# A change to a kernel

A Trainium2 kernel in raw Bass. Each change is traced through the code before it is run; then its result is given, and at the end why.

## The inputs

From the reference program:

~~~python
D_MODEL = 1024
BATCH = 1
SEQ = 1024
DEPTH = 1
N_MEM = 256
HEAD_DIM = 64
MIX_WIDTH = D_MODEL
NSA_HEADS = (MIX_WIDTH // 2) // HEAD_DIM
NSA_KV_GROUPS = 2
NSA_HPG = NSA_HEADS // NSA_KV_GROUPS
NSA_WIDTH = NSA_HEADS * HEAD_DIM
NSA_KV_WIDTH = NSA_KV_GROUPS * HEAD_DIM
CMP_BLOCK = 32
CMP_STRIDE = 16
CMP_HIDDEN = 2 * HEAD_DIM
SEL_BLOCK = 64
SEL_TOPK = 8
WINDOW = 512
Q_BLOCK = 128
RET_HEADS = (MIX_WIDTH - NSA_WIDTH) // HEAD_DIM
RET_WIDTH = RET_HEADS * HEAD_DIM
RET_CHUNK = 128
ROPE_BASE = 10000.0
PROJ_WIDTH = NSA_WIDTH + 6 * NSA_KV_WIDTH + 3 * NSA_HEADS + 4 * RET_WIDTH
PROJ_SPLIT_POINTS = (NSA_WIDTH, NSA_WIDTH + 6 * NSA_KV_WIDTH,
                     NSA_WIDTH + 6 * NSA_KV_WIDTH + 3 * NSA_HEADS)
MEM_HEADS = 4
MEM_WIDTH = MEM_HEADS * HEAD_DIM
N_GROUPS = 4
EXPERTS_PER_GROUP = 8
N_EXPERTS = N_GROUPS * EXPERTS_PER_GROUP
TOP_K_IN_GROUP = 2
EXPERT_FF = D_MODEL // 4
MOE_BLOCK = 128
EPS = 1e-6
NEG_INF = -1e30
FORCE_SCORE = 1e9
~~~

The reference program's inputs, by name, type and shape:

~~~text
x: float32 [1, 1024, 1024]
mem: float32 [1, 256, 1024]
mix_norm: float32 [1, 1024]
w_in: float32 [1, 1024, 3352]
nsa_q_norm: float32 [1, 64]
nsa_kcmp_norm: float32 [1, 64]
nsa_ksel_norm: float32 [1, 64]
nsa_kwin_norm: float32 [1, 64]
cmp_pos_k: float32 [1, 32, 64]
cmp_pos_v: float32 [1, 32, 64]
cmp_k_w1: float32 [1, 2048, 128]
cmp_k_w2: float32 [1, 128, 64]
cmp_v_w1: float32 [1, 2048, 128]
cmp_v_w2: float32 [1, 128, 64]
nsa_out_norm: float32 [1, 512]
ret_out_norm: float32 [1, 512]
w_out: float32 [1, 1024, 1024]
mem_x_norm: float32 [1, 1024]
mem_kv_norm: float32 [1, 1024]
mem_wq: float32 [1, 1024, 256]
mem_wkv: float32 [1, 1024, 512]
mem_q_norm: float32 [1, 64]
mem_k_norm: float32 [1, 64]
mem_wo: float32 [1, 256, 1024]
ffn_norm: float32 [1, 1024]
router_group_w: float32 [1, 1024, 4]
router_group_b: float32 [1, 4]
router_expert_w: float32 [1, 4, 1024, 8]
router_expert_b: float32 [1, 4, 8]
exp_w_gate: float32 [1, 32, 1024, 256]
exp_w_up: float32 [1, 32, 1024, 256]
exp_w_down: float32 [1, 32, 256, 1024]
~~~

## The kernel

This version passes the check below. Parts that the changes do not touch are left out, as marked.

~~~python
from contextlib import ExitStack
import numpy as np
import concourse.bass as bass
from concourse import mybir
F32 = mybir.dt.float32
F32R = mybir.dt.float32r
BF16 = mybir.dt.bfloat16
I32 = mybir.dt.int32
ALU = mybir.AluOpType
ACT = mybir.ActivationFunctionType
AX = mybir.AxisListType
P = 128
# ... lines 13 to 16 left out
HD = 64
# ... lines 18 to 28 left out
NE = 32
EG = 8
FF = 256
MAXI = 48
SLOTS = 4
STEPS = 3
ROUNDS = NE // SLOTS - 1
BASE = 4 + STEPS * ROUNDS
# ... lines 37 to 53 left out
LATE, NLATE = pack([("before", 128), ("ones", 128), ("iota", 128), ("thr", 16), ("tie", 32), ("free", 32), ("first", 32), ("left", 32), ("nth", 32), ("pref8", 8),
# ... lines 55 to 77 left out
def phase_project(nc, m, io):
    with ExitStack() as st:
# ... lines 80 to 125 left out
        with nc.Block() as block:
# ... lines 127 to 171 left out
            def _(act):
# ... lines 173 to 188 left out
                def keep_q(i):
# ... lines 190 to 196 left out
                    nc.scalar.activation(m.kcvcT[:, :, bass.ts(i, P)],
# ... lines 198 to 204 left out
                def body(i, last):
                    act.wait_ge(s["xrs"], i + 1)
                    evac(i, RQ)
                    if i:
                        keep_q(i - 1)
                    evac(i, RK)
                    if not last:
                        square(i + 1)
                        if i + 2 < NT:
                            load_x(i + 2)
                    if i:
                        keep_k(i - 1)
                    evac(i, RV)
                    act.wait_ge(s["turned"], 5 * i + 1)
                    nc.scalar.activation(rqT[:], tp[1][:].rearrange("p (k q) -> p k q", k=4),
                                         ACT.Copy).then_inc(s["evac"], 1)
                    evac(i, Q)
                    act.wait_ge(s["turned"], 5 * i + 2)
                    nc.scalar.activation(rkT[:], tp[0][:].rearrange("p (k q) -> p k q", k=4),
                                         ACT.Copy).then_inc(s["evac"], 1)
                    evac(i, KV1)
                    evac(i, KV2)
                    evac(i, RG)
                    act.wait_ge(s["raw"], 7 * i + 7)
                    nc.scalar.activation(m.gate[:, bass.ts(i, 24)], raw[:, KV2, 256:280], ACT.Sigmoid)
                    if i:
                        act.wait_ge(s["oout"], 16 * i)
                    nc.scalar.activation(sg[:], raw[:, RG, :], ACT.Sigmoid).then_inc(s["sig"], 1)
# ... lines 233 to 235 left out
                for i in range(NT):
                    body(i, i == NT - 1)
# ... lines 238 to 240 left out
            def _(pool):
# ... lines 242 to 250 left out
                def split(i):
                    pool.wait_ge(s["evac"], 5 * i + 5)
                    for b, t in enumerate((m.ksT, m.kwT)):
                        nc.gpsimd.tensor_copy(t[:, :, bass.ts(i, P)], kt[:, b]).then_inc(s["split"], 1)
                        pool.wait_ge(s["split"], 4 * i + 2 * b + 1)
                        nc.gpsimd.tensor_tensor(t[HD:P, :, bass.ts(i, P)], kt[HD:P, b], t[HD:P, :, bass.ts(i, P)],
                                                ALU.subtract).then_inc(s["split"], 1)
                        pool.wait_ge(s["split"], 4 * i + 2 * b + 2)
                def body(i, last):
                    if not last:
                        scale_x(i + 1)
                    if i:
                        split(i - 1)
                    pool.wait_ge(s["raw"], 7 * i + 6)
                    nc.gpsimd.tensor_copy(m.vs[:, bass.ts(i, P)], raw[:, KV1, 384:512])
                    nc.gpsimd.tensor_copy(m.vw[:, bass.ts(i, P)], raw[:, KV2, 128:256])
                    pool.wait_ge(s["ms"], i + 1)
                    nc.gpsimd.tensor_tensor(pw[:], stat[:], m.mhalf[:, 0:12], ALU.pow).then_inc(s["rs"], 1)
                    if not last:
                        root_x(i + 1)
                    pool.wait_ge(s["yms"], i + 1)
                    nc.gpsimd.tensor_tensor(ypw[:], ystat[:, 0:8], m.mhalf[:, 0:8], ALU.pow).then_inc(s["yrs"], 1)
# ... lines 273 to 279 left out
                for i in range(NT):
                    body(i, i == NT - 1)
                split(NT - 1)
            @block.vector
            def _(dve):
# ... lines 285 to 298 left out
                def body(i, last):
# ... lines 300 to 365 left out
                for i in range(NT):
                    body(i, i == NT - 1)
            @block.tensor
            def _(pe):
# ... lines 370 to 397 left out
                def body(i):
                    if i:
                        pe.wait_ge(s["scaled"], i + 2)
                    project(i, RQ)
                    if i:
                        turn_q(i - 1)
                    project(i, RK)
                    if i:
                        turn_k(i - 1)
                    project(i, RV)
                    if i == 0:
                        pe.wait_ge(s["const_in"], 32)
                    pe.wait_ge(s["roped"], 2 * i + 1)
                    if i:
                        pe.wait_ge(s["evac"], 5 * i - 1)
                    turn(1, [rq[:, k * P:(k + 1) * P] for k in range(4)])
                    project(i, Q)
                    pe.wait_ge(s["roped"], 2 * i + 2)
                    if i:
                        pe.wait_ge(s["evac"], 5 * i)
                    turn(0, [rk[:, k * P:(k + 1) * P] for k in range(4)])
                    project(i, KV1)
                    pe.wait_ge(s["evac"], 5 * i + 2)
                    for h in range(NH):
                        r = slice(HD * (h % 2), HD * (h % 2) + HD)
                        last = nc.tensor.matmul(inn[h % 2][:, (h // 2) * P:(h // 2 + 1) * P], rkT[r, h // 2, :],
                                                rqT[r, h // 2, :], start=True, stop=True)
                        if h >= 6:
                            last.then_inc(s["inner"], 1)
                    pe.wait_ge(s["raw"], 7 * i + 3)
                    for a in range(4):
                        last = nc.tensor.matmul(sp_[:, a * P:(a + 1) * P], rk[:, a * P:(a + 1) * P],
                                                raw[:, RV, a * P:(a + 1) * P], start=True, stop=True)
                    last.then_inc(s["upd"], 1)
                    project(i, KV2)
                    pe.wait_ge(s["masked"], 2 * i + 2)
                    project(i, RG)
                    pe.wait_ge(s["ready2"], i + 1)
                    for a in range(4):
                        nc.tensor.matmul(yp[:, a * P:(a + 1) * P], rqT[:, a, :], state[:, a, :], start=True,
                                         stop=False)
                        for h in (2 * a, 2 * a + 1):
                            last = nc.tensor.matmul(yp[:, h * HD:(h + 1) * HD], inT[:, h, :],
                                                    raw[:, RV, h * HD:(h + 1) * HD], start=False, stop=h % 2 == 1)
                    last.then_inc(s["y"], 1)
                for i in range(NT):
                    body(i)
# ... lines 445 to 650 left out
def load_gateup(eng, m, io, e, slot):
    eng.dma_start(m.slots[slot][:, 0:GATEUP], io["w_exp"][e][:, 0:GATEUP]).then_inc(m.w_sem[slot], 16)
def load_down(eng, m, io, e, slot):
    eng.dma_start(m.slots[slot][:, GATEUP:], io["w_exp"][e][:, GATEUP:]).then_inc(m.down_sem[slot], 16)
def load_expert(eng, m, io, e, slot):
    load_gateup(eng, m, io, e, slot)
    load_down(eng, m, io, e, slot)
# ... lines 658 to 825 left out
def phase_attend(nc, m, io):
    units = list(attention_units())
    before = list(m.taken)
    with ExitStack() as st:
# ... lines 830 to 855 left out
        with nc.Block() as block:
# ... lines 857 to 982 left out
            def _(dve):
# ... lines 984 to 1001 left out
                STEPS = 6
                def finish(i, step):
# ... lines 1004 to 1009 left out
                    elif step == 2:
# ... lines 1011 to 1014 left out
                    elif step == 3:
                        done(nc.vector.tensor_tensor(t2[:], t1[:], t1[:], ALU.mult))
                    elif step == 4:
# ... lines 1018 to 1020 left out
                    elif step == 5:
# ... lines 1022 to 1032 left out
                for u in range(U + 3 + STEPS):
# ... lines 1034 to 1040 left out
                    elif i >= 1 and since <= STEPS:
# ... lines 1042 to 1045 left out
def phase_mix(nc, m, io, out):
# ... lines 1047 to 1052 left out
    with ExitStack() as st:
# ... lines 1054 to 1063 left out
        big, e8, key, km = [sb("x" + n, [P, c]) for n, c in (("big", NE), ("e8", EG), ("key", EG), ("km", 1))]
# ... lines 1065 to 1080 left out
        with nc.Block() as block:
            @block.sync
            def _(sp):
                def load(t):
                    if t >= 2:
                        sp.wait_ge(s["turned"], use["A", t - 2] + 2)
                    sp.dma_start(o[t % 2][:], ocv[t]).then_inc(o_in[t % 2], 16)
                    sp.dma_start(m.x1[:, t, :], xv[t]).then_inc(o_in[t % 2], 16)
                load(0)
# ... lines 1090 to 1094 left out
                for step in range(1, len(steps)):
                    if step < NT:
                        load(step)
# ... lines 1098 to 1112 left out
            def _(pe):
# ... lines 1114 to 1136 left out
                def product(X, t):
# ... lines 1138 to 1147 left out
                    elif X == "B":
# ... lines 1149 to 1154 left out
                    elif X == "F":
# ... lines 1156 to 1161 left out
                    elif X == "C":
# ... lines 1163 to 1168 left out
                    elif X == "D":
# ... lines 1170 to 1186 left out
            def _(act):
# ... lines 1188 to 1199 left out
                def work(X, t):
# ... lines 1201 to 1203 left out
                    elif X == "E":
                        act.wait_ge(s["x2"], 2 * t + 2)
                        nc.scalar.activation(junk[:], m.x1[:, t, :], ACT.Square, accum_out=ssE[:]).then_inc(s["sqE"], 1)
                    elif X == "B":
                        act.wait_ge(s["mmB"], t + 1)
                        nc.scalar.activation(qraw[:], qb[:, 0:256], ACT.Copy).then_inc(s["qraw"], 1)
                    elif X == "C":
# ... lines 1211 to 1242 left out
            def _(dve):
# ... lines 1244 to 1267 left out
                def work(X, t):
# ... lines 1269 to 1279 left out
                    elif X == "B":
# ... lines 1281 to 1289 left out
                    elif X == "C":
# ... lines 1291 to 1295 left out
                    elif X == "D":
# ... lines 1297 to 1301 left out
                    elif X == "E":
# ... lines 1303 to 1313 left out
                    elif X == "F":
# ... lines 1315 to 1329 left out
def phase_route(nc, m, io):
    with ExitStack() as st:
# ... lines 1332 to 1335 left out
        hot = sb("rhot", [P, 2, NT, NE])
        both = sb("rboth", [P, NT, NE])
        place, prod = sb("rplace", [P, NT, NE]), sb("rprod", [P, 2, NT, NE])
        cnt, key, rank, pairs, item_of, cap, here, more, over, ovst, ones = [
            sb("r" + n, [P, NE]) for n in "cnt key rank pairs itemof cap here more over ovst one".split()]
        versus = sb("rversus", [P, NE, NE])
        cmp_ = sb("rcmp", [P, NE, 7])
# ... lines 1343 to 1351 left out
        with nc.Block() as block:
# ... lines 1353 to 1363 left out
            def _(pe):
# ... lines 1365 to 1367 left out
                nc.tensor.matmul(pp[:, 0:256], m.c("before"), rows, start=True, stop=False)
                for t in range(NT - 1):
                    last = nc.tensor.matmul(pp[:, NE * (t + 1):256], m.c("ones"),
                                            bc(both[:, t, :].unsqueeze(1), [P, NT - 1 - t, NE]),
# ... lines 1372 to 1382 left out
            def _(dve):
# ... lines 1384 to 1394 left out
                v, nth, second, side, ovend = m.pair, m.nth, m.second, m.side, m.ovend
                dve.wait_ge(s["counted"], 1)
                done(red(cnt[:], tot[:, 0:256].rearrange("p (t e) -> p e t", t=NT), AX.X, ALU.add))
                done(stt(key[:], cnt[:], float(NE), m.c("tie"), ALU.mult, ALU.add))
                done(tt(versus[:], bc(key[:].unsqueeze(1), [P, NE, NE]), bc(key[:].unsqueeze(2), [P, NE, NE]),
# ... lines 1400 to 1403 left out
                done(tt(nth[:], v[:], m.c("left"), ALU.mult))
                done(tt(nth[:], nth[:], pairs[:], ALU.subtract))
                done(tt(nth[:], nth[:], m.c("nth"), ALU.add))
                done(ts(second[:], nth[:], 6.5, None, ALU.is_gt))
                done(ts(side[:], second[:], -2.0, 1.0, ALU.mult, ALU.add))
                done(tt(side[:], side[:], v[:], ALU.mult))
                done(stt(item_of[:], nth[:], float(STEPS), side[:], ALU.mult, ALU.add))
# ... lines 1411 to 1417 left out
                done(stt(more[:], v[:], 64.0, cnt[:], ALU.mult, ALU.add))
                thr = m.c("thr")[:, 1:8]
                done(tt(cmp_[:], bc(more[:].unsqueeze(2), [P, NE, 7]), bc(thr.unsqueeze(1), [P, NE, 7]), ALU.is_gt))
# ... lines 1421 to 1423 left out
                done(stt(more[:], ovst[:], 2.0, v[:], ALU.mult, ALU.add))
                done(ts(more[:], more[:], 64.0, float(P * (BASE - 1)), ALU.mult, ALU.add))
                done(tt(more[:], more[:], here[:], ALU.subtract))
                dve.wait_ge(s["placed"], 1)
                every = lambda t: bc(t[:].unsqueeze(1), [P, NT, NE])
                pos = pp[:, 0:256].rearrange("p (t e) -> p t e", t=NT)
                done(tt(place[:], pos, every(cap), ALU.is_ge))
                done(tt(place[:], place[:], every(more), ALU.mult))
                done(tt(place[:], place[:], every(here), ALU.add))
                done(tt(place[:], place[:], pos, ALU.add))
                done(tt(prod[:], hot[:], bc(place[:].unsqueeze(1), [P, 2, NT, NE]), ALU.mult))
# ... lines 1435 to 1437 left out
                done(ts(item[:], item[:], -float(3 << 22), None, ALU.add))
                done(stt(row[:], item[:], -float(P), at[:], ALU.mult, ALU.add))
                done(tt(hits[:], bc(m.c("item").unsqueeze(1), [P, 2 * NT, MAXI]),
                        bc(flat(item).unsqueeze(2), [P, 2 * NT, MAXI]), ALU.is_equal))
                tt(ihot[:, :, 0], hits[:], bc(m.c("place").unsqueeze(2), [P, 2 * NT, MAXI]),
                   ALU.mult).then_inc(s["ihot"], 1)
                tt(ihot[:, :, 1], hits[:], bc(m.c("tile").unsqueeze(2), [P, 2 * NT, MAXI]),
                   ALU.mult).then_inc(s["ihot"], 1)
                for b in range(2 * NT // PART):
                    c = slice(b * PART, (b + 1) * PART)
                    tt(rhot[:, c], bc(m.c("iota").unsqueeze(1), [P, PART, P]),
                       bc(flat(row)[:, c].unsqueeze(2), [P, PART, P]), ALU.is_equal).then_inc(s["rhot"], 1)
                done(nc.vector.memset(m.rows[:], NONE))
                done(ts(m.rounds[:], ovend[:, NE - 1:NE], float(ROUNDS - 1), None, ALU.add))
                dve.wait_ge(s["mapped"], 1)
                done(nc.vector.tensor_copy(small[:, 0:MAXI], rm[:, 0:MAXI]))
                done(nc.vector.scalar_tensor_tensor(tok[:], rm[:, MAXI:2 * MAXI], float(P), small[:, 0:MAXI], ALU.mult,
                                                    ALU.add))
                done(ts(small[:, 0:MAXI], tok[:], 0.0, float(NONE + 1), ALU.is_equal, ALU.mult))
                done(nc.vector.scalar_tensor_tensor(tok[:], tok[:], -1.0, small[:, 0:MAXI], ALU.add, ALU.add))
                done(nc.vector.tensor_copy(m.rows[:, 0:BASE], tok[:, 0:BASE]))
                done(nc.vector.tensor_copy(spread(m.rows), tok[:, BASE:MAXI]))
def spread(t):
    n = MAXI - BASE
    return t[:, BASE:BASE + STEPS * n].rearrange("p (o j) -> p o j", j=STEPS)[:, :, 1]
def phase_experts(nc, m, io, out):
    with ExitStack() as st:
        sem = phase_semaphores(nc, m)
        sb = lambda n, s, d=F32: st.enter_context(nc.sbuf_tensor(n, s, d))
        ps = lambda n, w=512: st.enter_context(nc.psum_tensor(n, [P, w], F32))
        idx, to = [[sb(f"e{n}{j}", [P, 1], I32) for j in range(STEPS)] for n in ("idx", "to")]
        mark, omark, ymark, bmark, zero = [sb(n, [P, 1], I32) for n in "emark eomark eymark ebmark ezero".split()]
        xg, y = m.xg, m.y
        xT = sb("exT", [P, KT, P])
        sg, h = sb("esg", [P, FF]), sb("eh", [P, FF])
        hT = sb("ehT", [P, 2, P])
        whot = sb("ewh", [P, 2 * NT, 3, MAXI], BF16)
        gw, rec = [sb("e" + n, [P, NT]) for n in ("gw", "rec")]
        wts, left = [sb("e" + n, [P, 2, NT]) for n in ("wts", "left")]
        part = [sb(f"epart{j}", [P, 2, NT], BF16) for j in range(3)]
        maps, wrow = sb("emaps", [P, 3, MAXI]), sb("ewrow", [P, 4 + STEPS * TURNS_MAX])
        lane, versus, listed = sb("elane", [P, NE]), sb("eversus", [P, NE, NE]), sb("elisted", [P, NE])
        most, full = sb("emost", [P, 5]), sb("efull", [P, 1], I32)
        tp = [ps("etp0"), ps("etp1")]
        gu, th = ps("egu"), ps("eth")
        yp = [ps("eyp0"), ps("eyp1")]
        wm = ps("ewm")
        s = {n: sem("e_" + n) for n in (
            "idx turned xT0 xT1 gated silu h hturned hT down y mark omark ymark bmark chain whot weighed cleared to "
            "listed").split()}
        got, kept, back = [[sem(f"e_{n}{j}") for j in range(STEPS)] for n in ("got", "kept", "back")]
        rows_out = out.rearrange("b s d -> (b s) d")
        PRE = [1, 1, 2]
        def nth(b, j):
            return j if b is None else STEPS * b + 4 + j
        def buf(b, j):
            return (j + 2) % STEPS if b is None else j
        def used(b, j):
            return (2 if j == 3 else 1) if b is None else b + PRE[j] + 1
        def after(b, j):
            if b is None:
                return (None, j + 1) if j < 3 else (0, 0)
            return (b, j + 1) if j < STEPS - 1 else (b + 1, 0)
        def slots(b, j):
            return (j,) if b is None else ((0,), (1, 2), (3,))[j]
        def lanes(b, j):
            n = len(slots(b, j))
            return [(slot, slice(i * P // n, (i + 1) * P // n)) for i, slot in enumerate(slots(b, j))]
        def last_of(eng):
            return eng.value_load(m.rounds[0:1, 0:1], min_val=ROUNDS - 1, max_val=TURNS_MAX - 1)
        def over_items(eng, body):
            last = last_of(eng)
            for j in range(4):
                body(None, j)
            with eng.Fori(0, last + 1) as b:
                for j in range(STEPS):
                    body(b, j)
            return last
        with nc.Block() as block:
            @block.sync
# ... lines 1518 to 1547 stand in the diff
                def row_of(b, j):
                    return m.rows[:, bass.ds(nth(b, j), 1)]
                def gather(b, j):
                    n, k = nth(b, j), buf(b, j)
                    if b is not None or j == 3:
                        pool.wait_ge(s["turned"], 2 * n - 4)
                    if b is not None or j:
                        pool.wait_ge(s["mark"], n)
                    nc.gpsimd.tensor_copy(idx[k][:], row_of(b, j)).then_inc(s["idx"], 1)
                    pool.wait_ge(s["idx"], n + 1)
                    nc.gpsimd.tensor_tensor(mark[:], idx[k][:], idx[k][:], ALU.add).then_inc(s["mark"], 1)
                    nc.gpsimd.indirect_dma_start(xg[k][:], None, m.h_d, bass.IndirectOffsetOnAxis(idx[k][:], 0),
                                                 bounds_check=S - 1, oob_is_err=False).then_inc(got[k], 16)
                def bring(b, j, adjacent=None):
                    n, k = nth(b, j), buf(b, j)
                    if b is not None or j >= 2:
                        two_ago = (k + 1) % STEPS
                        pool.wait_ge(kept[two_ago], 16 if b is None else 16 * (b + (1, 2, 2)[j]))
                    if adjacent is not None:
                        pool.wait_ge(kept[2], 16 * b + 16 + adjacent)
                    if b is not None or j:
                        pool.wait_ge(s["omark"], n)
                    nc.gpsimd.tensor_tensor(omark[:], zero[:], zero[:], ALU.add).then_inc(s["omark"], 1)
                    nc.gpsimd.tensor_copy(to[k][:], row_of(b, j)).then_inc(s["to"], 1)
                    pool.wait_ge(s["to"], n + 1)
                    nc.gpsimd.tensor_tensor(bmark[:], to[k][:], to[k][:], ALU.add).then_inc(s["bmark"], 1)
                    nc.gpsimd.indirect_dma_start(y[k][:], None, rows_out, bass.IndirectOffsetOnAxis(to[k][:], 0),
                                                 bounds_check=S - 1, oob_is_err=False).then_inc(back[k], 16)
                def add(b, j):
                    n, k = nth(b, j), buf(b, j)
                    pool.wait_ge(s["y"], n + 1)
                    pool.wait_ge(s["bmark"], n + 1)
                    if b is not None or j:
                        pool.wait_ge(s["ymark"], n)
                    nc.gpsimd.tensor_tensor(ymark[:], zero[:], zero[:], ALU.add).then_inc(s["ymark"], 1)
                    nc.gpsimd.indirect_dma_start(rows_out, bass.IndirectOffsetOnAxis(to[k][:], 0), y[k][:], None,
                                                 bounds_check=S - 1, oob_is_err=False).then_inc(kept[k], 16)
                pool.wait_ge(s["cleared"], 1)
                gather(None, 0)
                gather(None, 1)
                bring(None, 0)
                gather(None, 2)
                for j in range(3):
                    gather(*((None, 3) if j == 0 else (0, j - 1)))
                    bring(None, j + 1)
                    add(None, j)
                gather(0, 2)
                add(None, 3)
                pool.wait_ge(s["listed"], 1)
                whole = pool.value_load(full[0:1, 0:1], min_val=0, max_val=16)
                bring(0, 0)
                with pool.Fori(0, last) as b:
                    gather(b + 1, 0)
                    bring(b, 1)
                    add(b, 0)
                    gather(b + 1, 1)
                    bring(b, 2)
                    add(b, 1)
                    gather(b + 1, 2)
                    add(b, 2)
                    bring(b + 1, 0, whole)
                gather(last + 1, 0)
                bring(last, 1)
                add(last, 0)
                bring(last, 2)
                add(last, 1)
                add(last, 2)
                for j in range(STEPS):
                    pool.wait_ge(got[j], 16 * (last + PRE[j] + (2 if j == 0 else 1)))
                    pool.wait_ge(kept[j], 16 * (last + PRE[j] + 1))
            @block.tensor
            def _(pe):
                def turn_x(b, j):
                    k = buf(b, j)
                    pe.wait_ge(got[k], 16 * used(b, j))
                    for half in range(2):
                        for c in range(4):
                            last = nc.tensor.transpose(tp[half][:, c * P:(c + 1) * P],
                                                       xg[k][:, (4 * half + c) * P:(4 * half + c + 1) * P],
                                                       m.c("ident"))
                        last.then_inc(s["turned"], 1)
                def gates(b, j):
                    n = nth(b, j)
                    pe.wait_ge(s["xT0"], n + 1)
                    pe.wait_ge(s["xT1"], n + 1)
                    for slot, _ in lanes(b, j):
                        pe.wait_ge(m.w_sem[slot], 16 if b is None else 16 * b + 32)
                    for c in range(KT):
                        for slot, r in lanes(b, j):
                            last = nc.tensor.matmul(gu[r, :], xT[:, c, r], m.gateup[slot][:, c, :], start=c == 0,
                                                    stop=c == KT - 1)
                    last.then_inc(s["gated"], 1)
                def down(b, j, n):
                    pe.wait_ge(s["hT"], n + 1)
                    for slot, _ in lanes(b, j):
                        pe.wait_ge(m.down_sem[slot], 16 if b is None else 16 * b + 32)
                    if b is not None or j:
                        pe.wait_ge(s["y"], n)
                    for half in range(2):
                        for c in range(2):
                            for slot, r in lanes(b, j):
                                last = nc.tensor.matmul(yp[half][r, :], hT[:, c, r],
                                                        m.down[slot][:, c, 512 * half:512 * half + 512],
                                                        start=c == 0, stop=c == 1)
                    last.then_inc(s["down"], 1)
                def turn_h(b, j):
                    pe.wait_ge(s["h"], nth(b, j) + 1)
                    for c in range(2):
                        last = nc.tensor.transpose(th[:, c * P:(c + 1) * P], h[:, c * P:(c + 1) * P], m.c("ident"))
                    last.then_inc(s["hturned"], 1)
                def weigh():
                    pe.wait_ge(s["whot"], 3)
                    for n in range(2 * NT):
                        last = nc.tensor.matmul(wm[:, 0:3 * MAXI], m.rhot[:, n, :],
                                                whot[:, n].rearrange("p a i -> p (a i)"), start=n == 0,
                                                stop=n == 2 * NT - 1)
                    last.then_inc(s["weighed"], 1)
                def body(b, j):
                    gates(b, j)
                    if b is None and j == 0:
                        weigh()
                    turn_x(*after(b, j))
                    if b is None and j:
                        down(None, j - 1, j - 1)
                    elif b is not None and j:
                        down(b, j - 1, nth(b, j - 1))
                    elif b is not None:
                        down(b - 1, 2, STEPS * b + 3)
                    turn_h(b, j)
                keep_warm(nc, m, gu[:], 6)
                turn_x(None, 0)
                last = over_items(pe, body)
                down(last, 2, nth(last, 2))
            def take_x(eng, half, copy, b, j, sem_):
                eng.wait_ge(s["turned"], 2 * nth(b, j) + half + 1)
                copy(xT[:, 4 * half:4 * half + 4, :], tp[half][:].rearrange("p (k q) -> p k q", k=4)).then_inc(sem_, 1)
# ... lines 1684 to 1698 stand in the diff
                tt, ts, red = nc.vector.tensor_tensor, nc.vector.tensor_scalar, nc.vector.tensor_reduce
                def body(b, j):
                    n = nth(b, j)
                    dve.wait_ge(s["silu"], n + 1)
                    tt(h[:], sg[:], gu[:, FF:2 * FF], ALU.mult).then_inc(s["h"], 1)
                    take_x(dve, 1, copy, *after(b, j), s["xT1"])
                    if b is None and j == 0:
                        row_weights()
                    elif b is None:
                        add_y(buf(None, j - 1), used(None, j - 1), j - 1)
                    elif j:
                        add_y(j - 1, used(b, j - 1), nth(b, j - 1))
                    else:
                        add_y(2, b + 2, STEPS * b + 3)
                def add_y(k, uses, n):
                    dve.wait_ge(s["down"], n + 1)
                    dve.wait_ge(back[k], 16 * uses)
                    for half in range(2):
                        c = slice(512 * half, 512 * half + 512)
                        last = nc.vector.scalar_tensor_tensor(y[k][:, c], yp[half][:], wrow[:, bass.ds(n, 1)], y[k][:, c],
                                                              ALU.mult, ALU.add)
                    last.then_inc(s["y"], 1)
                def token_weights():
                    done(nc.vector.tensor_reduce(gw[:], m.gexp[:], AX.X, ALU.add))
                    done(nc.vector.reciprocal(gw[:], gw[:]))
                    done(nc.vector.tensor_scalar(rec[:], m.dexp[:], 1.0, None, ALU.add))
                    done(nc.vector.reciprocal(rec[:], rec[:]))
                    done(nc.vector.tensor_tensor(wts[:, 0, :], gw[:], rec[:], ALU.mult))
                    done(nc.vector.tensor_tensor(wts[:, 1, :], wts[:, 0, :], m.dexp[:], ALU.mult))
                    done(nc.vector.tensor_copy(part[0][:], wts[:]))
                    done(nc.vector.tensor_tensor(left[:], wts[:], part[0][:], ALU.subtract))
                    done(nc.vector.tensor_copy(part[1][:], left[:]))
                    done(nc.vector.tensor_tensor(left[:], left[:], part[1][:], ALU.subtract))
                    done(nc.vector.tensor_copy(part[2][:], left[:]))
                    for j in range(3):
                        nc.vector.tensor_tensor(whot[:, :, j], m.hits[:],
                                                bc(part[j][:].rearrange("p k t -> p (k t)").unsqueeze(2), [P, 2 * NT, MAXI]),
                                                ALU.mult).then_inc(s["whot"], 1)
                def row_weights():
                    dve.wait_ge(s["weighed"], 1)
                    done(nc.vector.tensor_copy(maps[:], wm[:, 0:3 * MAXI].rearrange("p (a i) -> p a i", a=3)))
                    done(nc.vector.tensor_tensor(maps[:, 0, :], maps[:, 0, :], maps[:, 1, :], ALU.add))
                    done(nc.vector.tensor_tensor(maps[:, 0, :], maps[:, 0, :], maps[:, 2, :], ALU.add))
                    done(nc.vector.tensor_copy(wrow[:, 0:BASE], maps[:, 0, 0:BASE]))
                    done(nc.vector.tensor_copy(spread(wrow), maps[:, 0, BASE:MAXI]))
                def lists():
                    stt = nc.vector.scalar_tensor_tensor
                    done(stt(lane[:], m.nth[:], float(SLOTS), m.side[:], ALU.mult, ALU.add))
                    done(stt(lane[:], m.second[:], -25.0, lane[:], ALU.mult, ALU.add))
                    done(tt(lane[:], lane[:], m.c("free"), ALU.mult))
                    done(tt(lane[:], lane[:], m.c("first"), ALU.add))
                    number = m.c("item")[:, 0:NE]
                    done(tt(versus[:], bc(lane[:].unsqueeze(1), [P, NE, NE]), bc(number.unsqueeze(2), [P, NE, NE]),
                            ALU.is_equal))
                    done(tt(versus[:], versus[:], bc(number.unsqueeze(1), [P, NE, NE]), ALU.mult))
                    done(red(listed[:], versus[:], AX.X, ALU.add))
                    done(nc.vector.tensor_copy(m.experts[:, 0:NE], listed[:]))
                    n = MAXI - BASE
                    done(tt(versus[:, 0:n], bc(m.ovend[:].unsqueeze(1), [P, n, NE]),
                            bc(m.c("item")[:, 0:n].unsqueeze(2), [P, n, NE]), ALU.is_le))
                    done(red(listed[:, 0:n], versus[:, 0:n], AX.X, ALU.add))
                    done(ts(listed[:, 0:n], listed[:, 0:n], float(NE - 1), None, ALU.min))
                    done(nc.vector.tensor_copy(m.experts[:, NE:NE + SLOTS * n].rearrange("p (o f) -> p o f", f=SLOTS),
                                               bc(listed[:, 0:n].unsqueeze(2), [P, n, SLOTS])))
                    done(red(most[:, 0:4], m.pair[:].rearrange("p (g e) -> p g e", g=4), AX.X, ALU.max))
                    done(red(most[:, 4:5], most[:, 0:4], AX.X, ALU.min))
                    ts(full[:], most[:, 4:5], -16.0, 16.0, ALU.mult, ALU.add).then_inc(s["listed"], 1)
                done = Chain(dve, s["chain"])
                nc.vector.memset(zero[:], 0).then_inc(s["cleared"], 1)
                done(nc.vector.memset(wrow[:], 0.0))
                token_weights()
                take_x(dve, 1, copy, None, 0, s["xT1"])
                lists()
                last = over_items(dve, body)
                add_y(2, last + PRE[2] + 1, nth(last, 2))
def build(nc, io, out):
    with ExitStack() as st:
        sb = lambda n, s, d=F32: st.enter_context(nc.sbuf_tensor(n, s, d))
        sem = lambda n: st.enter_context(nc.semaphore(n))
        m = Memory()
# ... lines 1779 to 1790 left out
        m.w_sem, m.down_sem = [[sem(f"{n}_sem{k}") for k in range(SLOTS)] for n in ("w", "down")]
# ... lines 1792 to 1797 left out
        W = KT * 2 * FF + 2 * D
        m.slot_size = W
        slot = lambda k: m.arena[:, k * W:(k + 1) * W]
        m.slots = [slot(k) for k in range(SLOTS)]
        m.gateup = [slot(k)[:, 0:KT * 2 * FF].rearrange("p (k f) -> p k f", k=KT) for k in range(SLOTS)]
        m.down = [slot(k)[:, KT * 2 * FF:W].rearrange("p (k d) -> p k d", k=2) for k in range(SLOTS)]
# ... lines 1804 to 1832 left out
        m.xg, m.y = [[sb(f"e{n}{j}", [P, D]) for j in range(STEPS)] for n in ("xg", "y")]
        m.gexp, m.dexp = sb("gexp", [P, NT, 4]), sb("dexp", [P, NT])
        m.pair, m.nth, m.second, m.side, m.ovend = [sb("r" + n, [P, NE]) for n in "pair nth second side ovend".split()]
        m.rhot, m.hits = sb("rrh", [P, 2 * NT, P], BF16), sb("rhits", [P, 2 * NT, MAXI])
        m.experts, m.rounds = sb("experts", [P, SLOTS * (TURNS_MAX + 1)], I32), sb("rounds", [P, 1], I32)
        m.rows = sb("rows", [P, 4 + STEPS * (TURNS_MAX + 1)], I32)
# ... lines 1839 to 1874 left out
def late_tables():
# ... lines 1876 to 1882 left out
    e = np.arange(NE)
    fixed = e % EG == 0
    nth = e - e // EG - 1
    t[:, at("tie")] = np.where(fixed, 1e6 - e, NE - 1 - e)[None, :]
    t[:, at("free")] = ~fixed[None, :]
    t[:, at("first")] = np.where(fixed, e // EG, 4)[None, :]
    t[:, at("nth")] = nth[None, :]
    t[:, at("left")] = 14 - nth[None, :]
# ... lines 1891 to 1894 left out
    t[:, at("thr4")] = SLOTS * np.arange(4)[None, :]
    return t
def rope_tables():
# ... lines 1898 to 1902 left out
    up, down = np.exp(place * lg[None, :, None]), np.exp(-place * lg[None, :, None]) * HD ** -0.5
    parts = [f(ang)[:, None, :] * w for w in (up, down) for f in (np.cos, np.sin)]
    return np.concatenate([p.reshape(S, NH * half) for p in parts], axis=1).astype(np.float32)
def kernel(**inputs):
# ... lines 1907 to 1916 left out
    arrays = {
# ... lines 1918 to 1928 left out
        "w_router": np.concatenate([a["router_group_w"][0], a["router_expert_w"][0].transpose(1, 0, 2).reshape(D, NE)],
                                   axis=1),
        "b_router": rows(np.concatenate([a["router_group_b"][0], a["router_expert_b"][0].reshape(NE)])),
        "w_exp": np.concatenate([
            np.concatenate([a[n][0].reshape(NE, P, KT, FF) for n in ("exp_w_gate", "exp_w_up")],
                           axis=3).reshape(NE, P, -1),
            a["exp_w_down"][0].reshape(NE, 2, P, D).transpose(0, 2, 1, 3).reshape(NE, P, -1)], axis=2),
# ... lines 1936 to 1939 left out
    io = {n: nc.dram_tensor("in_" + n, v.shape, mybir.dt.from_np(v.dtype), kind="ExternalInput").ap()
# ... lines 1941 to 1945 left out
~~~

## The check

Each version is built for the chip and then run in the instruction-level simulator with its race detector on. The run must end, and the outputs must be finite and agree with the reference within bounds. A version can fail by a data race, a semaphore race, a deadlock, NaN or inf, wrong values, a read of memory that it has not written, or a refusal by the build. The simulator fills memory that was never written with NaN and refuses most reads of bytes that still belong to an earlier tile. The race detector takes semaphore waits and drains, with what follows from them, as order. Queue order serves between TensorE's matmuls and transposes, except in the row-tile case below; on another engine it does not order a compute instruction's write after an earlier compute instruction's read, whatever the distance. It also counts as data races, when nothing orders them, two engines on one PSUM bank and 32-partition quadrant, reads included; two matmuls from different row tiles of one tiling mode into one bank and quadrant; and two Pool instructions in which different Q7 cores both read or both write the same 16 partitions, the cores being counted from each operand's start partition. A wait on an engine's compute instruction covers its earlier compute instructions. Most reads of SBUF or PSUM bytes last written under another tensor's name are refused, padding included.

## Change 1, to the kernel above

~~~diff
--- before.py
+++ after.py
@@ -1518,30 +1518,18 @@
             def _(sp):
                 last = last_of(sp)
                 sp.wait_ge(s["listed"], 1)
-                def expert(b, slot):
-                    return sp.value_load(m.experts[0:1, bass.ds(SLOTS * b + 4 + slot, 1)], min_val=0, max_val=NE - 1)
-                def load(b, slots_, gated=None, down=None):
-                    chosen = [(slot, expert(b, slot)) for slot in slots_]
-                    if down is None:
-                        sp.wait_ge(s["gated"], gated)
-                        for slot, e in chosen:
-                            load_gateup(sp, m, io, e, slot)
-                    else:
-                        sp.wait_ge(s["down"], down)
-                        for slot, e in chosen:
-                            load_down(sp, m, io, e, slot)
+                def load(b, slots_, gated):
+                    chosen = [sp.value_load(m.experts[0:1, bass.ds(SLOTS * b + 4 + slot, 1)], min_val=0, max_val=NE - 1)
+                              for slot in slots_]
+                    sp.wait_ge(s["gated"], gated)
+                    for slot, e in zip(slots_, chosen):
+                        load_gateup(sp, m, io, e, slot)
                 for slot in range(SLOTS):
-                    load(0, (slot,), gated=slot + 1)
-                    if slot:
-                        load(0, (slot - 1,), down=slot)
+                    load(0, (slot,), slot + 1)
                 with sp.Fori(0, last) as b:
-                    load(b + 1, (0,), gated=nth(b, 0) + 1)
-                    load(b, (3,), down=nth(b, 0))
-                    load(b + 1, (1, 2), gated=nth(b, 1) + 1)
-                    load(b + 1, (0,), down=nth(b, 0) + 1)
-                    load(b + 1, (3,), gated=nth(b, 2) + 1)
-                    load(b + 1, (1, 2), down=nth(b, 1) + 1)
-                load(last, (3,), down=nth(last, 0))
+                    load(b + 1, (0,), nth(b, 0) + 1)
+                    load(b + 1, (1, 2), nth(b, 1) + 1)
+                    load(b + 1, (3,), nth(b, 2) + 1)
             @block.gpsimd
             def _(pool):
                 last = last_of(pool)
@@ -1684,15 +1672,41 @@
             @block.scalar
             def _(act):
                 copy = lambda o, a: nc.scalar.activation(o, a, ACT.Copy)
-                def body(b, j):
+                def body(b, j, more=True):
                     n = nth(b, j)
                     act.wait_ge(s["gated"], n + 1)
                     nc.scalar.activation(sg[:], gu[:, 0:FF], ACT.Silu).then_inc(s["silu"], 1)
                     take_x(act, 0, copy, *after(b, j), s["xT0"])
                     act.wait_ge(s["hturned"], n + 1)
                     copy(hT[:], th[:, 0:2 * P].rearrange("p (k q) -> p k q", k=2)).then_inc(s["hT"], 1)
+                    if b is None and j == 0:
+                        act.wait_ge(s["listed"], 1)
+                    elif not more:
+                        pass
+                    elif b is None:
+                        refill(0, (j - 1,), j)
+                    elif j == 0:
+                        refill(b, (3,), n)
+                    else:
+                        refill(b + 1, slots(b, j - 1), n)
+                def refill(b, slots_, downs):
+                    chosen = [act.value_load(m.experts[0:1, bass.ds(SLOTS * b + 4 + slot, 1)], min_val=0, max_val=NE - 1)
+                              for slot in slots_]
+                    act.wait_ge(s["down"], downs)
+                    for slot, e in zip(slots_, chosen):
+                        load_down(act, m, io, e, slot)
                 take_x(act, 0, copy, None, 0, s["xT0"])
-                over_items(act, body)
+                last = last_of(act)
+                for j in range(4):
+                    body(None, j)
+                with act.Fori(0, last) as b:
+                    for j in range(STEPS):
+                        body(b, j)
+                for j in range(STEPS):
+                    body(last, j, j == 0)
+                for slot in range(SLOTS - 1):
+                    act.wait_ge(m.down_sem[slot], 16 * last + 48)
+                act.wait_ge(m.down_sem[3], 16 * last + 32)
             @block.vector
             def _(dve):
                 copy = lambda o, a: nc.vector.tensor_copy(o, a)
~~~

### Trace

1. The hunks, in order.
 - Sync block: `load` loses its `down` branch. It keeps only `load_gateup` after `s["gated"]`, and every `load_down` and every `s["down"]` wait leaves SP.
 - Scalar block, `body`: gains `more=True` and a tail that waits on `s["listed"]` or calls `refill`.
 - Scalar block, `refill`: reads `m.experts`, waits on `s["down"]`, issues `load_down` on the ACT queue. It writes columns GATEUP onward of `m.slots[slot]` and adds 16 to `m.down_sem[slot]`.
 - Scalar block, driver: `over_items(act, body)` becomes four `body(None, j)`, `Fori(0, last)`, and three `body(last, j, j == 0)`. Closing waits follow: `16 * last + 48` on `down_sem[0..2]` and `16 * last + 32` on `down_sem[3]`.

2. SP gateup. The old order was gated loads for slots 0 to 3 of turn 0, then per b slot 0 after `nth(b,0)+1`, slots 1 and 2 after `nth(b,1)+1`, slot 3 after `nth(b,2)+1`. The new order has the same thresholds: 1, 2, 3, 4, then for b=0 5, 6, 7. `nth(0,0)` = 4, so gated>=5 is the first loop gate. The `w_sem` counts are unchanged. SP now waits only on gated and can run further ahead of `down`, but the gateup columns are read only by `gates`, whose last matmul increments `gated`. Closed.

3. Does ACT read `m.experts` before it is written? `body(None, 0)` ends with `act.wait_ge(s["listed"], 1)`, and the first `refill` comes in `body(None, 1)`. In `lists()` both `m.experts` copies go through `done`, and the instruction that increments `listed` follows them on DVE; a wait on it covers earlier ones. `lists()` stands before DVE's `over_items` and needs only `take_x(dve, 1, ...)`, so no cycle with ACT arises. Closed.

4. Down thresholds on the first trips.
 - `body(None,1)`: `refill(0,(0,),1)`. PE issues `down(None,0)` in its own `body(None,1)` before `turn_h(None,1)`; down becomes 1.
 - `body(None,2)`: slot 1 at down>=2. `body(None,3)`: slot 2 at down>=3.
 - `body(0,0)`: n = 4, `refill(0,(3,),4)`. PE runs `down(-1,2,3)` there, using slot 3; down becomes 4.
 - `body(0,1)`: n = 5, `refill(1,(0,),5)`, after `down(0,0)`, the fifth.
 - `body(0,2)`: n = 6, `refill(1,(1,2),6)`, after `down(0,1)`.

 Each refill waits for the matmul that ends the reads of the same down columns, so there is no write over a live read.

5. Can the ACT wait on `down` close a loop with PE? PE's `down` for item n-1 needs `hT` >= n (given in the preceding ACT body), `y` >= n-1 and `down_sem` of that slot. In `body(0,1)` PE's `down(0,0)` waits `down_sem[0]` >= 16*0+32 = 32: initial 16 plus the refill ACT issued in `body(None,1)`. For slot 3 `down(0,2)` runs in PE's `body(1,0)` and needs 32; ACT refilled slot 3 in `body(0,0)`. Slots 1 and 2 for `down(0,1)` were refilled in `body(None,2)` and `body(None,3)`. The supply always precedes the demand, so the running loop does not block. `y` comes from DVE's `add_y`, which does not wait on these ACT loads except through `down`.

6. Last bodies. `body(last,0,True)` calls `refill(last,(3,),nth(last,0))`, as the old `load(last, (3,), down=nth(last, 0))` did. `body(last,1,False)` and `body(last,2,False)` pass. PE's final `down(last,2,...)` needs `down_sem[3]` >= 16*last+32, which that refill supplies.

7. Do the closing waits match the increments? Count slot 0. The initial load gives 16; its call is not printed, but the value is fixed by PE: it waits 16 for item `None` and 32 for turn 0, which follows one refill. A second initial load would let turn 0 read before its refill landed, against the passing base. Refills of slot 0: turn 0 from `body(None,1)`, then turns b+1 for b = 0..last-1 in `Fori(0, last)`, in all last+1. The upper bound is exclusive: Pool's `Fori(0, last)` is followed by the items of `last` by hand, and `over_items` uses `last + 1` to include it. The total is 16 + 16*(last+1) = 16*last + 32.

8. Slots 1 and 2 count the same way: turn 0 in `body(None,2)` and `body(None,3)`, turns 1..last in the loop. Slot 3: turns 0..last-1 from `body(b,0)`, turn last from `body(last,0)`, again last+1 refills, total 16*last+32. So the wait on `down_sem[3]` is exact.

9. With the smallest value, last = ROUNDS-1 = 6 (ROUNDS = 32//4-1 = 7): `down_sem[0]` ends at 16+16*7 = 128. The wait asks 16*6+48 = 144. Could a further increment come? The bodies with j=1 and j=2 of `last`, which would have refilled turn last+1, are switched off by `more=False`; SP no longer issues `load_down`; no other printed engine in this block touches `down_sem`. For any value of `last` the wait lies 16 above the final value.

10. Remaining places. The register-valued wait target is of the form Pool already uses, `16 * (last + ...)`. DMA from the scalar queue is legal HWDGE by the Trainium skill's DMA page, where the full 16 is what means landed; a value 16 short therefore cannot be met by partial arrivals. New SBUF names: none. No earlier race appears in steps 2 to 6.

11. Weighing: the refill logic keeps its order and counts, but ACT's closing `act.wait_ge(m.down_sem[slot], 16 * last + 48)` for slot 0 asks for one more load than is ever issued, on every schedule. ACT should never leave the block, so the forecast is a hang at the end of the expert phase.

Verdict before the run: it deadlocks (chance of passing: 4 in 100).

### Result

The version deadlocked.

~~~text
DeadlockException: Deadlock detected!
simulate(): machine quiescent with 5 timeline(s) still parked — deadlock:
  The program has branches, so an instruction said to be still to come may never run.
  Core 0: ACT is stuck at I-10298 (EventSemaphore, just after kernel.py:1674): down_sem0 (Sem108) is 128 and must be >= 144. Everything found on this core that adds to it has run; SP I-2217 (DMACopy, kernel.py:654) is the last in program order.
  Core 0: DVE is stuck at I-10518 (EventSemaphore, just after kernel.py:1732): barrier_Pool_Activation_PE_DVE_SP_release (Sem97) is 0 and must be >= 1. PL I-10523 (EventSemaphore) would add 4, but comes 1 instruction after I-10522, where PL is stuck.
  Core 0: PE is stuck at I-10516 (EventSemaphore, just after kernel.py:1637): barrier_Pool_Activation_PE_DVE_SP_release (Sem97) is 0 and must be >= 1. PL I-10523 (EventSemaphore) would add 4, but comes 1 instruction after I-10522, where PL is stuck.
  Core 0: SP is stuck at I-10520 (EventSemaphore): barrier_Pool_Activation_PE_DVE_SP_release (Sem97) is 0 and must be >= 1. PL I-10523 (EventSemaphore) would add 4, but comes 1 instruction after I-10522, where PL is stuck.
  Core 0: PL is stuck at I-10522 (EventSemaphore): barrier_Pool_Activation_PE_DVE_SP_gather (Sem96) is 3 and must be >= 4. ACT I-10513 (Drain) would add 1, but comes 3 instructions after I-10298, where ACT is stuck.
~~~

## Trying a fix

Step 9 of the trace found this fault. The message's `down_sem0` at 128 is its 16 + 16*7, and the missed 144 is `16 * last + 48` with `last` = 6. Slots 1 and 2 carry the same excess, so all four closing waits must ask `16 * last + 32`.

~~~diff
--- before.py
+++ after.py
@@ -1705,7 +1705,6 @@
                 for j in range(STEPS):
                     body(last, j, j == 0)
-                for slot in range(SLOTS - 1):
-                    act.wait_ge(m.down_sem[slot], 16 * last + 48)
-                act.wait_ge(m.down_sem[3], 16 * last + 32)
+                for slot in range(SLOTS):
+                    act.wait_ge(m.down_sem[slot], 16 * last + 32)
             @block.vector
             def _(dve):
~~~

Each slot receives one first load and `last + 1` refills, so `16 * last + 32` is its exact final count and ACT can reach the barrier that the other four engines await. The refills still wait for the matmuls that read their columns. The remaining risk is a race between the ACT-issued loads and something unprinted, which the deadlock may have hidden; the recount of thresholds and counts makes it small. Chance of passing: 92 in 100.

The patched version passed the check.

The pass confirms that all four slots reach `16 * last + 32`; it was not run on a chip. The patch cures the fault and gives up nothing. The "must" in "all four closing waits must ask" is too strong: PE's `down` already waits for `16 * b + 32` on each slot, at `b` = `last` too, so the block needs no closing wait. "One first load" rests on a left-out line for every slot, inferred from PE's waits.

## Why change 1 failed

A wait must not ask for more than the increments issued. The Trainium skill's "Debugging Trainium Hangs" names unsatisfiable semaphore waits as a cause of hangs.

Before the change SP issued the loads and had no closing wait on them. PE's `pe.wait_ge(m.down_sem[slot], 16 if b is None else 16 * b + 32)` guarded every load, and at `b = last` it asks for the full final count.

A chip would hang too (not run).

The trace in hindsight. The forecast before the run was right. Step 9 decided it, on the counts of steps 7 and 8, which hold.

Step 7 rested on left-out lines for the single initial load, inferred from PE's waits of 16 and then 32. It also took the upper bound of `Fori` as exclusive from Pool's loop. The message bore both out for slot 0. The running loop that step 5 cleared did finish, since PE stood at the end-of-block barrier. Step 8's slot 3 wait was never reached in the failing run, because ACT stopped at slot 0; the patched version keeps it and met it.

To carry over. When a wait on a semaphore is added, count every increment that can reach it: over the prologue, the loop and the peeled last turn, leaving out the calls that a flag switches off. The wait's target must not be above that total.
